# A change to a kernel

A Trainium2 kernel in Tile for eight cores. Each change is traced through the code before it is run; then its result is given, and at the end why.

## The inputs

From the reference program:

~~~python
D_MODEL = 1024
BATCH = 1
SEQ = 2048
DEPTH = 1
GRID_W = 64
CTX_LEN = 256
MLA_HEADS = 8
MLA_NOPE = 64
MLA_ROPE = 32
MLA_V = 64
Q_LORA = 256
KV_LORA = 128
MLA_WIDTH = MLA_HEADS * MLA_V
NA_HEADS = 8
NA_DIM = 64
NA_KR = 8
NA_KC = 16
NA_WIDTH = NA_HEADS * NA_DIM
ROPE_THETA = 10000.0
Q_BLOCK = 128
EPS = 1e-6
KV_SPLITS = (KV_LORA, MLA_ROPE, NA_WIDTH, NA_WIDTH)
Q_SPLITS = (Q_LORA, MLA_WIDTH, NA_WIDTH, NA_WIDTH, D_MODEL, D_MODEL)
KV_COLS = KV_LORA + MLA_ROPE + 2 * NA_WIDTH
IN_WIDTH = KV_COLS + Q_LORA + MLA_WIDTH + 2 * NA_WIDTH + 2 * D_MODEL
kernel_name = "hybrid_mla_natten_gated_dit_layer"
_drawn_inputs = setup_float32
def setup_float32(seed: int = 0) -> dict:
    key = jax.random.key(0)
    ks = jax.random.split(key, 20)
    n = jax.random.normal
    D = D_MODEL
    return {
        "x": n(ks[0], (BATCH, SEQ, D), jnp.float32),
        "c": n(ks[1], (BATCH, D), jnp.float32),
        "ctx": n(ks[2], (BATCH, CTX_LEN, D), jnp.float32),
        "c_ctx": n(ks[3], (D,), jnp.float32),
        "w_mod": n(ks[4], (DEPTH, D, 3 * D), jnp.float32) * (0.5 * D ** -0.5),
        "b_mod": n(ks[5], (DEPTH, 3 * D), jnp.float32) * 0.01,
        "norm_g": 1.0 + 0.05 * n(ks[6], (DEPTH, D), jnp.float32),
        "w_in": n(ks[7], (DEPTH, D, IN_WIDTH), jnp.float32) * D ** -0.5,
        "g_cq": 1.0 + 0.05 * n(ks[8], (DEPTH, Q_LORA), jnp.float32),
        "w_uq": n(ks[9], (DEPTH, Q_LORA, MLA_HEADS * (MLA_NOPE + MLA_ROPE)), jnp.float32) * Q_LORA ** -0.5,
        "g_ckv": 1.0 + 0.05 * n(ks[10], (DEPTH, KV_LORA), jnp.float32),
        "w_ukv": n(ks[11], (DEPTH, KV_LORA, MLA_HEADS * (MLA_NOPE + MLA_V)), jnp.float32) * KV_LORA ** -0.5,
        "rpb": 0.02 * n(ks[12], (DEPTH, NA_HEADS, 2 * NA_KR - 1, 2 * NA_KC - 1), jnp.float32),
        "w_oa": n(ks[13], (DEPTH, MLA_WIDTH, D), jnp.float32) * MLA_WIDTH ** -0.5,
        "w_ob": n(ks[14], (DEPTH, NA_WIDTH, D), jnp.float32) * NA_WIDTH ** -0.5,
        "w_out": n(ks[15], (DEPTH, D, D), jnp.float32) * D ** -0.5,
        "final_g": 1.0 + 0.05 * n(ks[16], (D,), jnp.float32),
    }
def setup_float32(seed=0):
    import zlib
    import numpy as np
    out = dict(_drawn_inputs(seed))
    spreads = {}
    factors = {'ctx': 6.11,
     'c_ctx': 2.781,
     'b_mod': 8.0,
     'norm_g': 8.0,
     'g_cq': 8.0,
     'w_uq': 6.605,
     'g_ckv': 8.0,
     'rpb': 64.0}
    for name, (base, spread) in spreads.items():
        noise = np.random.default_rng([zlib.crc32(name.encode()), seed]).standard_normal(out[name].shape)
        drawn = base * np.exp(spread * noise) if base else spread * noise
        out[name] = __import__('jax').numpy.asarray(drawn.astype(out[name].dtype))
    for name, factor in factors.items():
        out[name] = (out[name] * factor).astype(out[name].dtype)
    return out
def setup_inputs():
    return {k: jnp.asarray(v).astype(jnp.bfloat16) for k, v in setup_float32(0).items()}
~~~

## The kernel

This version passes the check below. Parts that the changes do not touch are left out, as marked.

~~~python
import contextlib
import ml_dtypes
import numpy as np
import concourse.bass as bass
import concourse.tile as tile
from concourse import mybir
from concourse.libnrt import PhysicalAddress, get_dma_mask_from_physical, logical_to_physical_core_id
F32, F16, BF = mybir.dt.float32, mybir.dt.float16, mybir.dt.bfloat16
AX = mybir.AxisListType
OP = mybir.AluOpType
AF = mybir.ActivationFunctionType
G8 = [list(range(8))]
ALL = ("core_a", "core_b", "hbm")
NEG = -1.0e30
C_CKV, C_KB, C_VB, C_CQ, C_ZA, C_QB, C_ZB, C_GA, C_GB = 0, 160, 672, 1184, 1440, 1952, 2464, 2976, 4000
def input_shard_spec():
    return {
        "x": (None, ALL, None),
        "ctx": (None, ALL, None),
        "w_mod": (None, None, ALL),
        "b_mod": (None, ALL),
        "rpb": (None, ALL, None, None),
    }
def to_rank0(logical, node):
    src = logical_to_physical_core_id(logical, node, trn_type="TRN2")
    dst = logical_to_physical_core_id(logical - logical % 8, node, trn_type="TRN2")
    return PhysicalAddress.from_phys(dst), get_dma_mask_from_physical(src, dst)
def rope_tables():
# ... lines 29 to 32 left out
    for r in range(8):
        t = r * 256 + np.arange(256)
        pos = np.stack([t // 64, t % 64])
        for p in range(32):
            h, b, j = p // 16, (p % 16) // 8, p % 8
            ang = (pos[h].astype(np.float32) * np.float32(freqs[j])).astype(np.float64)
            c, s = np.cos(ang), np.sin(ang) * (-1.0 if b == 0 else 1.0)
            kt[r, p, :256], kt[r, 32 + p, :256] = c, s
            kt[r, p, 256:] = 1.0
# ... lines 42 to 44 left out
def toeplitz_selector():
    e = np.zeros((32, 64, 64), np.float32)
    for kc in range(64):
        for w in range(64):
            o = kc - w + 15
            if 0 <= o < 31:
                e[o, kc, w] = 1.0
    return e
def column_mask():
    w = np.arange(64)
    c0 = np.clip(w - 8, 0, 48)
    kc = np.arange(64)
    ok = (kc[None, :] >= c0[:, None]) & (kc[None, :] < c0[:, None] + 16)
    return np.where(ok, 0.0, NEG).astype(np.float32)
def kernel(tc: tile.TileContext, ins: dict, outs: list) -> None:
# ... lines 60 to 66 left out
    quar_d = nc.inline_tensor(np.tile(np.eye(32, dtype=np.float32), (4, 4)), name="quarter")
# ... lines 68 to 70 left out
    def weave(*streams):
        units = []
        for si, (lst, lo, hi) in enumerate(streams):
            n = len(lst)
            units += [(lo + (hi - lo) * (i + 0.5) / n, si, i, f) for i, f in enumerate(lst)]
        for u in sorted(units, key=lambda u: u[:3]):
            u[3]()
    with contextlib.ExitStack() as es:
        ms = contextlib.ExitStack()
        EN = mybir.EngineType
        ms.enter_context(tc.manual_schedule(engines={EN.PE, EN.Pool, EN.Activation, EN.DVE}))
        cst = es.enter_context(tc.sbuf_pool(name="cst", bufs=1))
        w8 = es.enter_context(tc.sbuf_pool(name="w8", bufs=8))
        act = es.enter_context(tc.sbuf_pool(name="act", bufs=1))
        dr = es.enter_context(tc.tile_pool(name="dr", bufs=1, space=bass.MemoryType.DRAM))
# ... lines 86 to 92 left out
        def fill(shape, dt=F32):
            return ps_f.tile(shape, dt, name="f", tag="f")
        def side(shape, dt=F32):
            return ps_t.tile(shape, dt, name="st", tag="t")
        def after(dma, other):
            tc.add_manual_dep(
                dma.ins, other.ins.name,
                mybir.DependencyInfo(mybir.DependencyClass.Sync, mybir.DependencyReason.DATA), reason="DMA turn")
        turn, lag = [], [5]
        def queued(d, dep=None):
            if dep is not None:
                after(d, dep)
            if len(turn) >= lag[0]:
                after(d, turn[-lag[0]])
            turn.append(d)
        def loadw(name, c0, n, pool=None, dep=None):
            t = wp.tile([128, 8, n], BF, name=name) if pool is None else pool.tile([128, 8, n], BF, name="w8", tag="w8")
            for h in range(0, 8, 4):
                queued(nc.sync.dma_start(out=t[:, h : h + 4, :], in_=w_in[:, h : h + 4, c0 : c0 + n]), dep)
            return t
        sm = cst.tile([16, 128], BF, name="sm")
        sv = cst.tile([11, 128], BF, name="sv")
        sg = cst.tile([3, 128], BF, name="sg")
        idbf = cst.tile([128, 128], BF, name="idbf")
        id16 = cst.tile([128, 128], F16, name="id16")
        xt = act.tile([128, 2, 1024], BF, name="xt")
        ct = wp.tile([32, 1024], BF, name="ct")
        wm = wp.tile([128, 8, 384], BF, name="wm")
        rpbs = cst.tile([15, 31], BF, name="rpbs")
        sel = wp.tile([32, 64, 64], BF, name="sel")
        cmask = cst.tile([64, 64], F32, name="cmask")
        def row(ap):
            return ap.rearrange("(r f) -> r f", f=128)
        wmv = ins["w_mod"][0].rearrange("(k p) c -> p k c", p=128)
        epst = cst.tile([128, 1], F32, name="epst")
        nc.vector.memset(epst[:], 1e-6)
        pre = cst.tile([128, 2], F32, name="pre")
# ... lines 130 to 144 left out
        ones_bf = cst.tile([128, 512], BF, name="ones_bf")
        nc.vector.memset(ones_bf[:], 1.0)
        ones16 = cst.tile([128, 128], F16, name="ones16")
        nc.vector.memset(ones16[:], 1.0)
        mhalf = cst.tile([128, 3], F32, name="mhalf")
        nc.vector.memset(mhalf[:], -0.5)
        ssq = cst.tile([128, 3], F32, name="ssq")
        nc.vector.memset(ssq[:], 1.0)
        qT = act.tile([128, 2048], F16, name="qT")
        kT = act.tile([128, 2048], F16, name="kT")
        kTc = act.tile([128, 256], F16, name="kTc")
        V = act.tile([128, 18, 65], BF, name="V")
        nc.vector.memset(V[:, :, 64:65], 2.0)
        rpbT = cst.tile([32, 15], BF, name="rpbT")
# ... lines 159 to 163 left out
        def warm(n):
            p = fill([128, 512])
            for i in range(n):
                nc.tensor.matmul(p[:], ones_bf[:, 0:128], ones_bf[:], start=True, stop=True)
# ... lines 168 to 171 left out
        junk = wp.tile([128, 1024], BF, name="junk")
        junk2 = wp.tile([128, 1024], BF, name="junk2")
        th = cst.tile([128, 16], F32, name="th")
        sil = cst.tile([128, 16], F32, name="sil")
        sch = cst.tile([128, 2, 16], F16, name="sch")
# ... lines 177 to 180 left out
        rstd = cst.tile([128, 3], F32, name="rstd")
# ... lines 182 to 188 left out
        smt = cst.tile([128, 14], F32, name="smt")
        dg = cst.tile([128, 3, 128], F16, name="dg")
# ... lines 191 to 198 left out
        rstc = cst.tile([128, 1], F32, name="rstc")
# ... lines 200 to 203 left out
        modl = cst.tile([128, 3, 2], F32, name="modl")
# ... lines 205 to 208 left out
        ma = cst.tile([128, 8, 6], F32, name="ma")
# ... lines 210 to 217 left out
        wkr = wp.tile([128, 8, 64], BF, name="wkr")
# ... lines 219 to 226 left out
        for k in range(0, 8, 2):
            p = fill([128, 2, 256])
            for j in range(2):
                kc = slice((k + j) * 128, (k + j + 1) * 128)
                for t in range(2):
                    nc.tensor.matmul(
                        p[:, j, t * 128 : (t + 1) * 128], xt[:, t, kc], dg[:, t, :], start=True, stop=True
                    )
                xps.append(p[:, j, :])
        for k in range(8):
            nc.tensor.matmul(cxp[:, k, :], ct[:, k * 128 : (k + 1) * 128], dg[0:32, 2, 0:32], start=True, stop=True)
# ... lines 238 to 241 left out
        sa = cst.tile([128, 2, 8], F32, name="sa")
        ss_ = cst.tile([128, 2, 8], F32, name="ss_")
# ... lines 244 to 252 left out
        hT = act.tile([128, 8, 288], F16, name="hT")
        cxs = wp.tile([128, 8, 32], F32, name="cxs")
        def evac(kk, on_dve):
            if on_dve:
                nc.vector.tensor_scalar(
                    hT[:, kk, 0:256], xps[kk], sa[:, 0, kk : kk + 1], ss_[:, 0, kk : kk + 1], OP.mult, OP.add)
            else:
                nc.scalar.activation(
                    hT[:, kk, 0:256], xps[kk], AF.Identity, scale=sa[:, 0, kk : kk + 1], bias=ss_[:, 0, kk : kk + 1])
# ... lines 262 to 271 left out
        rpk = wp.tile([64, 288], F32, name="rpk")
        queued(nc.sync.dma_start(
            out=rpk[:], in_=ropek_d[bass.ds(pid, 1), :, :].rearrange("o p t -> (o p) t")), mod_sent)
        Wkb = loadw("Wkb", C_KB, 512, w8, mod_sent)
        wuqs = wp.tile([128, 2, 8, 96], BF, name="wuqs")
        queued(nc.sync.dma_start(
            out=wuqs[:], in_=ins["w_uq"][0].rearrange("(k p) (h c) -> p k h c", p=128, h=8)), mod_sent)
        wukv = wp.tile([128, 8, 128], BF, name="wukv")
        queued(nc.sync.dma_start(out=wukv[:], in_=ins["w_ukv"][0].rearrange("p (h c) -> p h c", h=8)), mod_sent)
        rpq = wp.tile([128, 2, 256], F32, name="rpq")
        queued(nc.sync.dma_start(
            out=rpq[:], in_=ropeq_d[bass.ds(pid, 1), :, :, :].rearrange("o p a t -> (o p) a t")), mod_sent)
        for t, d in ((rpbs, ins["rpb"][0, 0]), (sel, sel_d[:, :, :]), (cmask, mask_d[:, :])):
            queued(nc.sync.dma_start(out=t[:], in_=d), mod_sent)
        Wqb = loadw("Wqb", C_QB, 512, w8, mod_sent)
        lag[0] = 3
        Wvb = loadw("Wvb", C_VB, 512, w8, mod_sent)
        wuq = wp.tile([128, 2, 1024], BF, name="wuq")
        for k in range(2):
# ... lines 291 to 301 left out
        def proj(out_ap, W, c0, n, ntok):
            for k in range(8):
                nc.tensor.matmul(out_ap, W[:, k, c0 : c0 + n], hT[:, k, 0:ntok], start=(k == 0), stop=(k == 7))
        kbs = wp.tile([64, 8, 288], F16, name="kbs")
        qbs = wp.tile([64, 8, 256], F16, name="qbs")
        def na_proj(W, dst, n, c):
            p = fill([128, 512])
            proj(p[:, 0:n], W, c * 128, 128, n)
            scl = 0.125 if n == 256 else 1.0
            return lambda: (
                nc.scalar.activation(dst[:, 2 * c, :], p[0:64, 0:n], AF.Copy, scale=scl),
                nc.vector.tensor_scalar(dst[:, 2 * c + 1, :], p[64:128, 0:n], scl, None, op0=OP.mult),
            )
        sq = wp.tile([128, 3, 288], BF, name="sq")
        rk = wp.tile([128, 288], F32, name="rk")
        rq = wp.tile([128, 256], F32, name="rq")
        ckn = wp.tile([128, 288], F16, name="ckn")
        cqn = wp.tile([128, 2, 256], F16, name="cqn")
        ksend = wp.tile([96, 8, 288], F16, name="ksend")
        qsend = wp.tile([96, 8, 256], F16, name="qsend")
        kr1 = wp.tile([32, 288], F32, name="kr1")
        kr2 = wp.tile([32, 288], F32, name="kr2")
        ckp, krp, cqv = fill([128, 512]), fill([128, 512]), fill([128, 2, 256])
        for ts in (slice(0, 256), slice(256, 288)):
            for k in range(8):
                nc.tensor.matmul(ckp[:, ts], Wckv[:, k, 0:128], hT[:, k, ts], start=(k == 0), stop=(k == 7))
        nc.scalar.activation(sq[:, 0, :], ckp[:, 0:288], AF.Square)
        for j in range(2):
            proj(cqv[:, j, :], Wcq, j * 128, 128, 256)
        nc.scalar.activation(sq[:, 1:3, 0:256], cqv[:], AF.Square)
        nrm, nrq = side([128, 512]), side([128, 512])
        nc.tensor.matmul(nrm[:, 0:288], ones_bf[:, 0:128], sq[:, 0, :], start=True, stop=True)
        nc.scalar.activation(rk[:], nrm[:, 0:288], AF.Ln, scale=1.0 / 128, bias=epst[:])
        for k in range(8):
# ... lines 336 to 339 left out
        for j in range(2):
            nc.tensor.matmul(nrq[:, 0:256], ones_bf[:, 0:128], sq[:, 1 + j, 0:256], start=(j == 0), stop=(j == 1))
        nc.scalar.activation(rq[:], nrq[:, 0:256], AF.Ln, scale=1.0 / 256, bias=epst[:])
        nc.scalar.activation(rk[:], rk[:], AF.Exp, scale=-0.5)
# ... lines 344 to 363 left out
        SCL = float(96.0 ** -0.5)
        def upq(c0):
            p = fill([128, 2, 256])
            for j in range(2):
                for k in range(2):
                    nc.tensor.matmul(
                        p[:, j, :], wuq[:, k, c0 + j * 128 : c0 + j * 128 + 128], cqn[:, k, :], start=(k == 0), stop=(k == 1))
            return p
        def upk(h):
            p = fill([128, 512])
            for e in range(2):
                nc.tensor.matmul(
                    p[e * 64 : e * 64 + 64, 0:288], wukv[:, h + e, 0:64], ckn[:], start=True, stop=True)
            nc.scalar.copy(ksend[0:64, h, :], p[0:64, 0:288])
            nc.vector.tensor_copy(ksend[0:64, h + 1, :], p[64:128, 0:288])
        q1 = wp.tile([128, 2, 256], F32, name="q1")
        q2 = wp.tile([128, 2, 256], F32, name="q2")
        for h in range(0, 4, 2):
            upk(h)
        for i, (c0, qq) in enumerate(((512, q1), (768, q2))):
            nc.vector.tensor_tensor(
                qq[:], upq(c0)[:], rpq[:, i, :].unsqueeze(1).to_broadcast([128, 2, 256]), op=OP.mult)
# ... lines 386 to 392 left out
        for e in range(4):
            es_ = slice(e * 32, e * 32 + 32)
            (nc.gpsimd if e == 0 else nc.vector).tensor_tensor(q4[64:96, :, e, :], q1[es_, :, :], q2[es_, :, :], op=OP.add)
        for h in range(4, 8, 2):
            upk(h)
        tb2 = wp.tile([128, 14, 64], BF, name="tb2")
        def toep(hf):
            bp = fill([64, 32, 16])
            for kc in range(32):
                nc.tensor.matmul(bp[:, kc, 0:15], sel[:, hf * 32 + kc, :], rpbT[:], start=True, stop=True)
            cs = slice(hf * 32, hf * 32 + 32)
            def evac_():
                for par in range(2):
                    d0 = 1 - par
                    nc.vector.tensor_tensor(
                        tb2[par * 64 : par * 64 + 64, :, cs], bp[:, :, d0 : d0 + 14].rearrange("p c d -> p d c"),
                        cmask[:, cs].unsqueeze(1).to_broadcast([64, 14, 32]), op=OP.add)
            return evac_
        bt0 = toep(0)
        with tc.collective(replica_groups=G8, shared_outs=[qT[:], kT[:], kTc[:]], sems=1) as cc:
# ... lines 413 to 425 left out
            cc.wait_inc(s, n, acquire=[qT[:], kT[:], kTc[:]])
        Wza = loadw("Wza", C_ZA, 512, w8, x1_sent)
        Wzb = loadw("Wzb", C_ZB, 512, w8, x1_sent)
        Wgb = [loadw("Wgb", C_GB + j * 512, 512, w8, x1_sent) for j in range(2)]
        Wga = [loadw("Wga", C_GA, 512, w8, x1_sent)]
        vsend = wp.tile([128, 3, 8, 64], BF, name="vsend")
        vbs = wp.tile([128, 3, 8, 64], BF, name="vbs")
        def v_lat(t):
            n = 128 if t < 2 else 32
            vp = fill([128, 512])
            nc.tensor.matmul(vp[0:n, :], ckn[:, t * 128 : t * 128 + n], wukv[:, :, 64:128], start=True, stop=True)
            nc.scalar.copy(vsend[0:n, t, :, :], vp[0:n, :].rearrange("p (h f) -> p h f", h=8))
# ... lines 438 to 461 left out
        NV = [640, 512, 512, 512, 512]
        J0 = [2, 6, 4, 2, 0]
        btab = []
        def build_tables():
            for v in range(5):
                nr = NV[v] // 64
                t = cst.tile([128, NV[v] + 256], BF, name=f"btab{v}")
                nc.gpsimd.memset(t[:, NV[v] :], 0.0)
                tv = t[:, 0 : NV[v]].rearrange("p (r c) -> p r c", c=64)
                if v == 0:
# ... lines 472 to 475 left out
                    nc.gpsimd.tensor_copy(tv[64:128, 8, :], tb2[64:128, 10, :])
                else:
                    nc.gpsimd.tensor_copy(tv[:, :, :], tb2[:, J0[v] : J0[v] + nr, :])
                btab.append(t)
        kbT2 = act.tile([128, 2048], F16, name="kbT")
        qbT2 = act.tile([128, 2048], F16, name="qbT")
        kbTc2 = act.tile([128, 256], F16, name="kbTc")
        kbT, qbT, kbTc = kbT2[0:64, :], qbT2[0:64, :], kbTc2[0:64, :]
        Vn = act.tile([128, 18, 64], BF, name="Vn")
        vcd = dr.tile([8, 32, 64], BF, name="vcd")
        vnd = dr.tile([8, 32, 64], BF, name="vnd")
# ... lines 487 to 490 left out
        def s_stream(qd):
            cols = qT[:, qd * 512 : (qd + 1) * 512]
            mx = xtmp.tile([128, 4, 5], F32, name="mxa", bufs=2)
            mla[qd] = [mx, None, None]
            def main(i, o):
                s = fill([128, 512])
                nc.tensor.matmul(
                    s[:], cols[:, i * 128 : (i + 1) * 128], kT[:, o * 512 : o * 512 + 512], start=True, stop=True)
                nc.vector.tensor_reduce(mx[:, i, o : o + 1], s[:], axis=AX.X, op=OP.max)
            def ctxp(i2):
                s = fill([128, 512])
                for j in range(2):
                    i = i2 * 2 + j
                    nc.tensor.matmul(
                        s[:, j * 256 : j * 256 + 256], cols[:, i * 128 : (i + 1) * 128], kTc[:, :], start=True, stop=True)
                nc.vector.tensor_reduce(
                    mx[:, i2 * 2 : i2 * 2 + 2, 4], s[:].rearrange("p (i k) -> p i k", i=2), axis=AX.X, op=OP.max)
            us = [lambda i=i, o=o: main(i, o) for i in range(4) for o in range(4)]
            us += [lambda i2=i2: ctxp(i2) for i2 in range(2)]
            return us
        s0 = s_stream(0)
        weave((s0[:9], 0.0, 1.0), ([lambda t=t: v_nb(t) for t in range(3)], 0.0, 1.0))
        outs2 = [V[:], vcd[:], qbT, kbT, kbTc, Vn[:], vnd[:]]
        with tc.collective(replica_groups=G8, shared_outs=outs2, sems=1) as cc:
# ... lines 515 to 543 left out
        tmp = es.enter_context(tc.sbuf_pool(name="tmp", bufs=2, reuse_waits="tile"))
        Wga.append(loadw("Wga", C_GA + 512, 512, w8))
        def loadrows(ap):
            t = w8.tile([128, 4, 1024], BF, name="w8", tag="w8")
            for h in range(2):
                queued(nc.sync.dma_start(
                    out=t[:, 2 * h : 2 * h + 2, :], in_=ap[h * 256 : h * 256 + 256, :].rearrange("(k p) c -> p k c", p=128)))
            return t
# ... lines 552 to 554 left out
        fg = cst.tile([128, 512], BF, name="fg")
# ... lines 556 to 559 left out
        fgq = cst.tile([128, 256], BF, name="fgq")
# ... lines 561 to 564 left out
        quar = cst.tile([128, 128], F32, name="quar")
        queued(nc.sync.dma_start(out=quar[:], in_=quar_d[:, :]))
        half = cst.tile([128, 128], F32, name="half")
# ... lines 568 to 571 left out
        szT = late.tile([128, 2, 4, 256], BF, name="szT")
        tg = late.tile([128, 2, 8, 256], F16, name="tg")
        zlate = []
        def gate_z(br, W, c):
            p = fill([128, 2, 256])
            for j in range(2):
                proj(p[:, j, :], W, (c * 2 + j) * 128, 128, 256)
            tz = tmp.tile([128, 512], F32, name="tz", bufs=1)
            pf = p[:].rearrange("p a f -> p (a f)")
            nc.scalar.activation(tz[:], pf, AF.Tanh, scale=0.5)
            zlate.append(lambda: nc.vector.scalar_tensor_tensor(
                szT[:, br, c * 2 : c * 2 + 2, :].rearrange("p a f -> p (a f)"), tz[:], 1.0, pf, OP.add, OP.mult))
        def gate_g(br, W, c):
            p = fill([128, 2, 256])
            for j in range(2):
                proj(p[:, j, :], W[c // 2], ((c % 2) * 2 + j) * 128, 128, 256)
            nc.scalar.activation(
                tg[:, br, c * 2 : c * 2 + 2, :].rearrange("p a f -> p (a f)"),
                p[:].rearrange("p a f -> p (a f)"), AF.Tanh, scale=0.5)
        gbc = cst.tile([128, 1024], F32, name="gbc")
        gd = tmp.tile([128, 8, 128], F16, name="gd", bufs=1)
        gh = cst.tile([128, 8], F32, name="gh")
# ... lines 594 to 597 left out
        def gate_bc(hf):
            gp = fill([128, 512])
            for j in range(4):
                nc.tensor.matmul(gp[:, j * 128 : (j + 1) * 128], ones16[:], gd[:, hf * 4 + j, :], start=True, stop=True)
            nc.scalar.copy(gbc[:, hf * 512 : hf * 512 + 512], gp[:])
        def gate_fold(i):
            hs = slice((i % 2) * 512, (i % 2) * 512 + 512)
            w = wout[i // 8][:, (i // 2) % 4, hs]
            nc.gpsimd.tensor_tensor(w, w, gbc[:, hs], op=OP.mult)
        osA = act.tile([64, 3, 8, 64], BF, name="osA")
        orA = act.tile([64, 3, 8, 64], BF, name="orA")
        osL = act.tile([32, 2, 8, 64], BF, name="osL")
        orL = act.tile([32, 2, 8, 64], BF, name="orL")
        osB = act.tile([128, 2, 8, 64], BF, name="osB")
        orB = act.tile([128, 2, 8, 64], BF, name="orB")
        yB = late.tile([128, 8, 256], BF, name="yB")
        na = {}
        def na_geom(i):
            R, c = i % 8, i // 8
            p_ = 2 * R + c
            var = {0: 1, 1: 2, 14: 3, 15: 4}.get(p_, 0)
            t0 = {0: 0, 1: 0, 14: 12, 15: 12}.get(p_, p_ - 2)
            return R, c, p_, var, t0, NV[var]
        def na_s(i, part):
            if part == 0:
                for e in range(2):
                    na[i + e] = [fill([128, 512]), None]
            else:
                for e in range(2):
                    na[i + e][1] = fill([128, 512])
# ... lines 628 to 638 left out
            for e in range(2):
                R, c, p_, var, t0, nw = na_geom(i + e)
                n = nw + 256
                if part == 0:
                    lg = tmp.tile([128, 896], F32, name="lg", bufs=3)
                    mx = tmp.tile([128, 2], F32, name="mx", bufs=3)
# ... lines 645 to 651 left out
                nm = tmp.tile([128, 1], F32, name="nm", bufs=3)
                nc.vector.tensor_scalar(nm[:], mx[:, 1:2], -1.0, None, op0=OP.mult)
                na[i + e] = [lg, nm]
        def na_e(i):
            n = na_geom(i)[5] + 256
            lg, nm = na[i]
            pr = tmp.tile([128, 896], BF, name="pr", bufs=3)
            rs = tmp.tile([128, 1], F32, name="rs", bufs=5)
            nc.scalar.activation(pr[:, 0:n], lg[:, 0:n], AF.Exp, bias=nm[:], accum_out=rs[:])
            na[i] = [pr, rs]
        def na_t(i):
            R, c, p_, var, t0, nw = na_geom(i)
            pr, rs = na[i]
            nt = nw // 128
            tp = fill([128, 7, 128], BF)
            for j in range(nt + 2):
                nc.tensor.transpose(tp[:, j, :], pr[:, j * 128 : (j + 1) * 128], idbf[:])
            pt = tmp.tile([128, 7, 128], BF, name="pt")
            nc.scalar.copy(pt[:, 0 : nt + 2, :], tp[:, 0 : nt + 2, :])
            na[i] = [pt, rs]
        def na_v(i):
            R, c, p_, var, t0, nw = na_geom(i)
            pt, rs = na.pop(i)
            nt = nw // 128
            on = fill([128, 64])
            for j in range(nt + 2):
                vt = t0 + j if j < nt else 16 + j - nt
                nc.tensor.matmul(on[:], pt[:, j, :], Vn[:, vt, :], start=(j == 0), stop=(j == nt + 1))
            ri = tmp.tile([128, 1], F32, name="ri")
            nc.vector.reciprocal(ri[:], rs[:])
            nc.vector.tensor_scalar(osB[:, c, R, :], on[:], ri[:], 0.5, OP.mult, OP.mult)
        def na_stream(lo, hi):
            us = []
            def unit(f, i):
                if lo <= i < hi:
                    us.append(lambda: f(i))
            for i in range(lo, hi + 4, 2):
                unit(lambda i: na_s(i, 0), i)
                unit(na_v, i - 4)
                unit(na_t, i - 2)
                unit(lambda i: na_s(i, 1), i)
                unit(na_v, i - 3)
                unit(na_t, i - 1)
# ... lines 695 to 697 left out
        def fin(qd):
            mx = mla[qd][0]
            m1 = tmp.tile([128, 4], F32, name="m1")
            nc.vector.tensor_reduce(m1[:], mx[:], axis=AX.X, op=OP.max)
            m16 = tmp.tile([128, 4], F16, name="m16")
            nc.vector.tensor_scalar(m16[:], m1[:], -1.0 / 256, None, op0=OP.mult)
            mt = fill([128, 512])
            for i in range(4):
                nc.tensor.matmul(
                    mt[:, i * 128 : (i + 1) * 128], m16[:, i : i + 1].to_broadcast([128, 128]), id16[:],
                    start=True, stop=True)
            nc.vector.tensor_copy(qT[96:97, qd * 512 : (qd + 1) * 512], mt[96:97, :])
        def t_stream(qd):
            cols = qT[:, qd * 512 : (qd + 1) * 512]
            st_ = {}
            def score(kt):
                st = side([128, 512])
                lk = kT[:, kt * 128 : (kt + 1) * 128] if kt < 16 else kTc[:, (kt - 16) * 128 : (kt - 15) * 128]
                nc.tensor.matmul(st[:], lk, cols, start=True, stop=True)
                pt = tmp.tile([128, 512], BF, name="pta", bufs=4)
                nc.scalar.activation(pt[:], st[:], AF.Exp)
                st_[kt] = pt
            def value(kt):
                if kt == 0:
                    mla[qd][1] = ps_o.tile([128, 4, 65], F32, name="oacc", tag="o")
                o_ = mla[qd][1]
                pt = st_.pop(kt)
                for i in range(4):
                    nc.tensor.matmul(
                        o_[:, i, :], pt[:, i * 128 : (i + 1) * 128], V[:, kt, :],
                        start=(kt == 0 and i == 0), stop=(kt == 17), skip_group_check=True)
                if kt == 17:
                    ri = tmp.tile([128, 4], F32, name="ria")
                    nc.vector.reciprocal(ri[:], o_[:, :, 64])
                    ov = osA[:, qd, :, :].rearrange("t (i e) f -> t i e f", e=2)
                    for e in range(2):
                        mark["os"] = nc.vector.tensor_tensor(
                            ov[:, :, e, :], o_[e * 64 : e * 64 + 64, :, 0:64],
                            ri[e * 64 : e * 64 + 64, :].unsqueeze(2).to_broadcast([64, 4, 64]), op=OP.mult)
            def step(k):
                if k < 18:
                    score(k)
                if k >= 2:
                    value(k - 2)
            return [lambda k=k: step(k) for k in range(20)]
        def t_half(h):
            cols = qT[:, 1536:2048].rearrange("p (r h t) -> p h r t", r=8, h=2)[:, h, :, :]
            st_ = {}
            def score(j):
                st = side([128, 2, 256])
                for e in range(2):
                    kt = 2 * j + e
                    lk = kT[:, kt * 128 : (kt + 1) * 128] if kt < 16 else kTc[:, (kt - 16) * 128 : (kt - 15) * 128]
                    nc.tensor.matmul(
                        st[:, e, :].rearrange("p (r t) -> p r t", r=8), lk, cols, start=True, stop=True)
                pt = tmp.tile([128, 2, 256], BF, name="pta", bufs=4)
                nc.scalar.activation(pt[:], st[:], AF.Exp)
                st_[j] = pt
            def value(j):
                if j == 0:
                    st_["o"] = ps_o.tile([128, 2, 65], F32, name="oacc", tag="o") if h == 0 else fill([128, 2, 65])
                o_ = st_["o"]
                pt = st_.pop(j)
                for e in range(2):
                    kt = 2 * j + e
                    for i in range(2):
                        nc.tensor.matmul(
                            o_[:, i, :], pt[:, e, i * 128 : (i + 1) * 128], V[:, kt, :],
                            start=(kt == 0 and i == 0), stop=(kt == 17), skip_group_check=True)
                if j == 8:
                    ri = tmp.tile([128, 2], F32, name="ria")
                    nc.vector.reciprocal(ri[:], o_[:, :, 64])
                    ov = osL[:, h, :, :].rearrange("t (i e) f -> t i e f", e=4)
                    for e in range(4):
                        mark["os"] = nc.vector.tensor_tensor(
                            ov[:, :, e, :], o_[e * 32 : e * 32 + 32, :, 0:64],
                            ri[e * 32 : e * 32 + 32, :].unsqueeze(2).to_broadcast([32, 2, 64]), op=OP.mult)
            def step(k):
                if k < 9:
                    score(k)
                if k >= 2:
                    value(k - 2)
            return [lambda k=k: step(k) for k in range(11)]
        def send_back(src, dst, c, i):
            n = tail.remote_dma_broadcast_einops(
                dst[:, c, :, :], src[:, c, :, :], remote_sem=tail.sems[i], rearrange="R p S f -> S p R f")
            tail.wait_inc(tail.sems[i], n, acquire=[dst[:, c, :, :]])
        def exchange_back(src, dst, c):
            with tc.collective(replica_groups=G8, shared_outs=[dst[:, c, :, :]], sems=1) as cc:
                n = cc.remote_dma_broadcast_einops(
                    dst[:, c, :, :], src[:, c, :, :], remote_sem=cc.sems[0], rearrange="R p S f -> S p R f")
                cc.wait_inc(cc.sems[0], n, acquire=[dst[:, c, :, :]])
        def b_stream(c):
            oz = tmp.tile([128, 4, 128], BF, name="ozb", bufs=2)
            cs = slice(c * 128, (c + 1) * 128)
            def tr():
                tp = fill([128, 4, 128], BF)
                sv = orB[:, c, :, :].rearrange("p h f -> p (h f)")
                for j in range(4):
                    nc.tensor.transpose(tp[:, j, :], sv[:, j * 128 : (j + 1) * 128], idbf[:])
                nc.vector.tensor_tensor(oz[:], tp[:], szT[:, 1, :, cs], op=OP.mult)
            def mm(j4):
                p = fill([128, 4, 128])
                for j in range(4):
                    jj = j4 * 4 + j
                    for k in range(4):
                        nc.tensor.matmul(
                            p[:, j, :], wob[:, k, jj * 128 : (jj + 1) * 128], oz[:, k, :], start=(k == 0), stop=(k == 3))
                nc.vector.scalar_tensor_tensor(
                    yB[:, j4 * 4 : j4 * 4 + 4, cs], tg[:, 1, j4 * 4 : j4 * 4 + 4, cs], 1.0, p[:], OP.add, OP.mult)
            return [tr] + [lambda j=j: mm(j) for j in range(2)]
        def o_stream(b_):
            big = b_ < 3
            nt = 64 if big else 32
            t0 = b_ * 64 if big else 192 + (b_ - 3) * 32
            nj = 128 // nt
            wd = 1024 // nj
            ts = slice(t0, t0 + nt)
            src = orA[:, b_, :, :] if big else orL[:, b_ - 3, :, :]
            fgt, sel_ = (fg, half) if big else (fgq, quar)
            d = {}
            def u0():
                tp = fill([128, 4, nt], BF)
                sv = src.rearrange("p h f -> p (h f)")
                for j in range(4):
                    nc.tensor.transpose(tp[:, j, :], sv[:, j * 128 : (j + 1) * 128], idbf[0:nt, 0:nt])
                d["oz"] = tmp.tile([128, 4, nt], BF, name=f"oz{nt}")
                nc.vector.tensor_tensor(d["oz"][:], tp[:], szT[:, 0, :, ts], op=OP.mult)
                d["yT"] = tmp.tile([128, 8, nt], BF, name=f"yT{nt}")
            def u1(hf):
                oz, yT = d["oz"], d["yT"]
                p = fill([128, 4, nt])
                for j in range(4):
                    for k in range(4):
                        nc.tensor.matmul(
                            p[:, j, :], woa[:, k, (hf * 4 + j) * 128 : (hf * 4 + j + 1) * 128], oz[:, k, :],
                            start=(k == 0), stop=(k == 3))
                t = tmp.tile([128, 4, nt], F32, name=f"yt{nt}")
                nc.vector.scalar_tensor_tensor(
                    t[:], tg[:, 0, hf * 4 : hf * 4 + 4, ts], 1.0, p[:], OP.add, OP.mult)
                nc.vector.tensor_tensor(yT[:, hf * 4 : hf * 4 + 4, :], t[:], yB[:, hf * 4 : hf * 4 + 4, ts], op=OP.add)
            def u2(part):
                yT = d["yT"]
                if part == 0:
                    d["p"] = fill([128, wd])
                p = d["p"]
                b = t0 % 128
                for k in range(5) if part == 0 else range(5, 9):
                    for j in range(nj):
                        cs = slice(j * wd, j * wd + wd)
                        if k == 0:
                            w, v = idbf[:, b : b + nt], xt[:, t0 // 128, cs]
                        else:
                            w, v = yT[:, k - 1, :], wout[(k - 1) // 4][:, (k - 1) % 4, cs]
                        nc.tensor.matmul(
                            p[j * nt : j * nt + nt, :], w, v, start=(k == 0), stop=(k == 8), tile_position=(0, j * nt))
            def sq():
                jk = tmp.tile([128, wd], BF, name="jk", bufs=1)
                d["so"] = tmp.tile([128, 1], F32, name="so")
                nc.scalar.activation(jk[:], d["p"][:], AF.Square, accum_out=d["so"][:])
            def pf():
                d["pf"] = tmp.tile([128, wd], F32, name="pf", bufs=2)
                nc.vector.tensor_tensor(d["pf"][:], d["p"][:], fgt[:], op=OP.mult)
            def u3():
                sp = fill([128, 1])
                nc.tensor.matmul(sp[:], sel_[:], d["so"][:], start=True, stop=True)
                rv = tmp.tile([128, 1], F32, name="rv")
                nc.vector.tensor_scalar(rv[:], sp[:], 1.0 / 1024, 1e-6, OP.mult, OP.add)
                d["rr"] = tmp.tile([128, 1], F32, name="rr")
                nc.gpsimd.tensor_tensor(d["rr"][:], rv[:], mhalf[:, 0:1], op=OP.pow)
            def res():
                d["res"] = tmp.tile([128, wd], BF, name="res")
                if b_ in (2, 3):
                    mark["res"] = nc.scalar.activation(d["res"][:], d["pf"][:], AF.Copy, scale=d["rr"][:])
                else:
                    mark["res"] = nc.vector.tensor_scalar(d["res"][:], d["pf"][:], d["rr"][:], None, op0=OP.mult)
            def send():
                for arm in tc.SwitchCoreId([EN.Pool], n=256):
                    pa, mask = to_rank0(arm.logical, arm.node_id_4)
                    rank = arm.logical % 8
                    tail.remote_dma(
                        gs[b_][:, rank, :], d["res"][:], remote_sem=tail.sems[3 + b_], pid=pa.pnc, routing_id=pa.rid,
                        dma_engine_mask=mask)
                    if rank == 0:
                        n = sum(bin(to_rank0(arm.logical + k, arm.node_id_4)[1]).count("1") for k in range(8))
                        tail.wait_inc(tail.sems[3 + b_], n, acquire=[gs[b_]])
            def out(late=None, parts=None):
                g = gs[b_]
                ov = outs[0][0].rearrange("(r x) d -> x r d", r=8)
                for j in range(nj) if parts is None else parts:
                    d_ = nc.sync.dma_start(
                        out=ov[ts, :, j * wd : j * wd + wd], in_=g[j * nt : j * nt + nt, :, :])
                    if late is not None:
                        after(d_, mark[late])
            return dict(u0=u0, u10=lambda: u1(0), u11=lambda: u1(1), u20=lambda: u2(0), u21=lambda: u2(1), sq=sq, pf=pf,
                        u3=u3, res=res, send=send, out=out)
        gz = [lambda b=b, W=W, c=c: gate_z(b, W, c) for b, W in ((0, Wza), (1, Wzb)) for c in range(2)]
        gb = [lambda hf=hf: gate_bc(hf) for hf in range(2)]
        gg = [lambda b=b, W=W, c=c: gate_g(b, W, c) for b, W in ((1, Wgb), (0, Wga)) for c in range(4)]
        gf = [lambda k=k: gate_fold(k) for k in range(16)]
        def zpop():
            while zlate:
                zlate.pop(0)()
        weave((s0[9:], 0.0, 0.65), (gz[:3], 0.0, 1.0), ([zpop] * 2, 0.3, 0.95))
        fin(0)
        zpop()
        ms.close()
        ms.enter_context(tc.manual_schedule(engines={EN.PE, EN.Pool}))
        gs = []
        def make_gs():
            for i in range(4):
                g = w8.tile([128, 8, 512], BF, name="w8", tag="w8")
                nc.gpsimd.memset(g[:], 0.0)
                if i < 3:
                    gs.append(g[:])
                else:
                    g2 = g[:].rearrange("p r d -> p (r d)").rearrange("p (h r d) -> p h r d", h=2, r=8)
                    gs.extend([g2[:, 0, :, :], g2[:, 1, :, :]])
        def at(t, f):
            return ([f], t, t)
        def pick(o, names):
            return [o[n] for n in names.split()]
        def run(o, names):
            for n in names.split():
                o[n]()
        o0 = o_stream(0)
        nas = na_stream(0, 16)
        weave(
            at(-0.02, gz[3]), at(-0.01, zpop),
            (t_stream(0), 0.0, 1.06), (t_stream(1), 1.0, 2.06), (t_stream(2), 2.0, 3.0),
            (s_stream(1), -0.06, 0.84), (s_stream(2), 0.94, 1.84), (s_stream(3), 1.9, 2.78),
            at(0.92, lambda: fin(1)), at(1.92, lambda: fin(2)), at(2.88, lambda: fin(3)),
            (nas, 0.0, 2.55), (gb, 0.2, 0.4), (gg, 0.15, 2.6), (gf, 0.9, 1.9),
            at(1.09, lambda: exchange_back(osA, orA, 0)), at(1.63, lambda: exchange_back(osB, orB, 0)),
            at(2.09, lambda: exchange_back(osA, orA, 1)), at(2.58, lambda: exchange_back(osB, orB, 1)),
            at(2.65, make_gs), (b_stream(0), 2.45, 2.6),
            (pick(o0, "u0 u10 u11 u20 u21 sq pf u3 res"), 2.7, 3.0))
        ms.close()
        es.enter_context(tc.manual_schedule(engines={EN.PE, EN.Pool, EN.Activation, EN.DVE}))
        o1, o2, o3, o4 = (o_stream(i) for i in range(1, 5))
        tail = es.enter_context(tc.collective(
            replica_groups=G8, shared_outs=[orA[:, 2, :, :], orL[:, 0, :, :], orL[:, 1, :, :]] + gs, sems=8))
        send_back(osA, orA, 2, 0)
        o0["send"]()
        mid = (b_stream(1) + pick(o1, "u0 u10 u11") + [o0["out"]] + pick(o1, "u20 u21 sq pf u3 res send out")
               + pick(o2, "u0 u10 u11 u20"))
        weave(
            (t_half(0), 0.0, 0.5), at(0.501, lambda: send_back(osL, orL, 0, 1)), (t_half(1), 0.47, 1.0),
            (mid, 0.0, 0.97))
        send_back(osL, orL, 1, 2)
        run(o3, "u0")
        run(o2, "u21 sq pf u3")
        run(o3, "u10 u11")
        run(o2, "res send")
        run(o3, "u20 u21 sq pf u3")
        run(o4, "u0 u10 u11")
        run(o3, "res send")
        o2["out"](None, (0,))
        run(o4, "u20 u21 sq pf u3 res send")
        o2["out"]("res", (1,))
        run(o3, "out")
        run(o4, "out")
~~~

## The check

Each version is built for the chip and then run in the instruction-level simulator with its race detector on. The run must end, and the outputs must be finite and agree with the reference within bounds. A version can fail by a data race, a semaphore race, a deadlock, NaN or inf, wrong values, a read of memory that it has not written, or a refusal by the build. The simulator fills memory that was never written with NaN and refuses most reads of bytes that still belong to an earlier tile. Tile gives a tile its slot at its first write; tiles of one tag take their slots in the order in which the code first writes them, while other ready work may be reordered; a deadlock over slots is found when the kernel is built.

## Change 1, to the kernel above

~~~diff
--- before.py
+++ after.py
@@ -904,15 +904,14 @@
         ms.close()
         ms.enter_context(tc.manual_schedule(engines={EN.PE, EN.Pool}))
         gs = []
-        def make_gs():
-            for i in range(4):
-                g = w8.tile([128, 8, 512], BF, name="w8", tag="w8")
-                nc.gpsimd.memset(g[:], 0.0)
-                if i < 3:
-                    gs.append(g[:])
-                else:
-                    g2 = g[:].rearrange("p r d -> p (r d)").rearrange("p (h r d) -> p h r d", h=2, r=8)
-                    gs.extend([g2[:, 0, :, :], g2[:, 1, :, :]])
+        def make_gs(i):
+            g = w8.tile([128, 8, 512], BF, name="w8", tag="w8")
+            nc.gpsimd.memset(g[:], 0.0)
+            if i < 3:
+                gs.append(g[:])
+            else:
+                g2 = g[:].rearrange("p r d -> p (r d)").rearrange("p (h r d) -> p h r d", h=2, r=8)
+                gs.extend([g2[:, 0, :, :], g2[:, 1, :, :]])
         def at(t, f):
             return ([f], t, t)
         def pick(o, names):
@@ -927,18 +926,18 @@
             (t_stream(0), 0.0, 1.06), (t_stream(1), 1.0, 2.06), (t_stream(2), 2.0, 3.0),
             (s_stream(1), -0.06, 0.84), (s_stream(2), 0.94, 1.84), (s_stream(3), 1.9, 2.78),
             at(0.92, lambda: fin(1)), at(1.92, lambda: fin(2)), at(2.88, lambda: fin(3)),
-            (nas, 0.0, 2.55), (gb, 0.2, 0.4), (gg, 0.15, 2.6), (gf, 0.9, 1.9),
+            (nas, 0.0, 2.55), (gb, 0.2, 0.4), (gg, 0.15, 2.4), (gf, 0.9, 1.9),
             at(1.09, lambda: exchange_back(osA, orA, 0)), at(1.63, lambda: exchange_back(osB, orB, 0)),
             at(2.09, lambda: exchange_back(osA, orA, 1)), at(2.58, lambda: exchange_back(osB, orB, 1)),
-            at(2.65, make_gs), (b_stream(0), 2.45, 2.6),
-            (pick(o0, "u0 u10 u11 u20 u21 sq pf u3 res"), 2.7, 3.0))
+            *[at(t, lambda i=i: make_gs(i)) for i, t in enumerate((0.72, 1.27, 1.97, 2.34))], (b_stream(0), 2.45, 2.6),
+            (pick(o0, "u0 u10 u11 u20 u21 sq pf u3"), 2.7, 3.0))
         ms.close()
         es.enter_context(tc.manual_schedule(engines={EN.PE, EN.Pool, EN.Activation, EN.DVE}))
         o1, o2, o3, o4 = (o_stream(i) for i in range(1, 5))
         tail = es.enter_context(tc.collective(
             replica_groups=G8, shared_outs=[orA[:, 2, :, :], orL[:, 0, :, :], orL[:, 1, :, :]] + gs, sems=8))
         send_back(osA, orA, 2, 0)
-        o0["send"]()
+        run(o0, "res send")
         mid = (b_stream(1) + pick(o1, "u0 u10 u11") + [o0["out"]] + pick(o1, "u20 u21 sq pf u3 res send out")
                + pick(o2, "u0 u10 u11 u20"))
         weave(
~~~

### Trace

1. The diff, in order.
 - `make_gs` becomes `make_gs(i)`: one w8-tag tile and one Pool memset per call.
 - `gg` ends at 2.4 instead of 2.6, which moves the eight `gate_g` units (f tag, reads of Wgb and Wga, writes of `tg`).
 - `at(2.65, make_gs)` becomes four calls at 0.72, 1.27, 1.97 and 2.34.
 - o0's list loses `res`, so eight units now fill 2.7 to 3.0.
 - `run(o0, "res send")` places o0's `res` after the entry of `tail` and after `send_back(osA, orA, 2, 0)`.

2. Shape of the new calls. `at(t, f)` gives `([f], t, t)`, and weave places that unit at t. The lambda binds `i=i`, so the calls run with i = 0, 1, 2, 3 in time order. `gs` receives one entry for each of i = 0, 1, 2 and two for i = 3, which is five entries in the order that `gs[b_]` indexes. `shared_outs=... + gs` is evaluated after the weave, when the list is complete. The sort key `u[:3]` has a unique (si, i) pair, so no functions are compared.

3. Slots of tag w8. `w8` has 8 buffers. Every printed tile is 8 KiB per partition: [128, 8, 512] and [128, 4, 1024], both bf16. The tiles are first written in the order Wkb, Wqb, Wvb, Wza, Wzb, Wgb0, Wgb1, Wga0, Wga1, then the row-loaded two wout, wob and woa (those lines are left out; their uses show four such operands), then four g tiles. Can g0 get a slot at 0.72? After `gz[3]` at -0.02, Wza and Wzb are finished. Live are Wgb0, Wgb1, Wga0, Wga1, woa, wob, wout0 and wout1, which is eight. So each g tile needs one gate weight to be released, and the placement of `gg` decides.

4. `gg` by hand. The span is 2.25 over 8 units, so unit i sits at 0.15 + 0.28125(i + 0.5): 0.291, 0.572, 0.853, 1.134, 1.416, 1.697, 1.978, 2.259. The list is Wgb with c = 0..3, then Wga with c = 0..3, and `W[c // 2]` gives Wgb0 to units 0 and 1, Wgb1 to 2 and 3, Wga0 to 4 and 5, Wga1 to 6 and 7. The last uses are therefore 0.572, 1.134, 1.697 and 2.259. The memsets at 0.72, 1.27, 1.97 and 2.34 each follow one of these. At the old end of 2.6 the last unit would have been at 2.447, after 2.34; the changed bound resolves that.

5. Can a memset wait on something behind it? Pool and PE are in code order in this section. The memset of g0 waits for PE's matmuls of unit 1, which stand earlier in code. Those need hT, the Wgb0 load and an f bank, whose earlier users are earlier work for ACT or DVE. No PE unit before 2.259 needs a Pool instruction placed after the memset that waits for it. The folds at 0.9 to 1.9 follow g0's memset, but their consumers are `u20` and `u21` past 2.8. No cycle is visible in the printed lines.

6. Could a g memset overwrite a weight still being read? The release of the old tile depends on all its accessors, which for Wgb0 are its loads and `proj` matmuls. `gate_g`'s activation reads PSUM, not the weight. The memset as first write carries the slot wait, so weights and g are ordered.

7. Interaction with collectives. Memsets of g1 and g2 now fall among `exchange_back` calls (1.09, 1.63, 2.09, 2.58). Their shared outputs are only `orA` and `orB` slices, so no remote write targets g there. Can a peer's result arrive in g on rank 0 before its memset? Remote writes to g happen only in `send`, within `tail`, whose `shared_outs` names all of gs and which is entered after all four memsets in code. All memsets come earlier than before, so the tie between memset and opening is kept. Peers' memsets of g also wait only on their own earlier PE work, so no cross-core cycle arises from the memsets.

8. Gate outputs. `tg[:, 1]` comes from units 0 to 3, ending at 1.134, and `b_stream(0)` reads it from 2.45. `tg[:, 0]` is complete in code at 2.259, and `u10` reads it past 2.7. The writers precede the readers, and their tile dependencies stand.

9. New spacing of o0: 0.0375 per unit. `u0` is at 2.719, `u10` 2.756, `u11` 2.794, `u20` 2.831, `u21` 2.869, `sq` 2.906, `pf` 2.944, `u3` 2.981. `u20` holds an f bank until `sq` and `pf` have read it, and `fin(3)` at 2.88 takes another. Could the tag run out? Before, `u21` was at 2.85, `fin(3)` at 2.88 and `sq` at 2.883, so the order was the same. The size of `ps_f` is left out, but `ckp, krp, cqv` are three f tiles live together, so two live tiles fit. s_stream(3) ends before 2.78. This closes.

10. The moved `res`. For b_ = 0 the branch is `nc.vector.tensor_scalar(d["res"][:], d["pf"][:], d["rr"][:], None, op0=OP.mult)`. Its inputs are SBUF tiles: `pf` written by DVE, `rr` by the Pool `pow` in `u3`, both in code before `tail`. The next tiles of `pf`, `rr` and `res` belong to o1, two buffers each, so o0's are not displaced. The `res` tag order remains o0, o1, o2, o3, o4.

11. Does moving `res` behind `send_back` create a hang? `send_back` issues its transfer and a `wait_inc` acquiring `orA[:, 2]`; the `res` operands do not touch that. Even if the wait held Pool, the `pow` was issued ahead of it. The Trainium skill's architecture page says that each engine has its own instruction stream, so DVE can run `res` meanwhile. The Trainium skill also says of VectorE that same-engine issue order does not make a read-after-write safe; the dependency on `pf` and the cross-engine one on `rr` are tracked through tile accesses, since these are ordinary tile reads. `send` then reads `d["res"]` after its writer in code, as o1's `res send` does inside `tail`. No DVE instruction before `res` waits on o0's `send`.

12. `mark["res"]` is overwritten by o1 to o4; its only reader, `o2["out"]("res", (1,))`, follows o4's `res`. The semaphores `tail.sems[3 + b_]` and their counts are unchanged.

13. Weighing. The riskiest new access is the early memset of a g tile over a gate weight's slot. It is covered by `gg` ending at 2.4, which puts each weight's last `proj` before the matching memset, and by the slot release. The left-out lines of na_s and na_stream could only matter through f-tag order, where the moved `gate_g` units are self-contained: one tile, one reader. No fault was found, so the forecast is that the version passes.

Verdict before the run: it passes the check (chance of passing: 90 in 100).

### Result

The version passed the check.

## Why change 1 passed

A near version read memory that it had not written, or went out of bounds:

~~~text
concourse.bass_interp.WorkerFailure: Worker process crashed during simulation: 5 (exit code 1)
Worker 5 raised RuntimeError: Attempt to read data for sbuf tensor w8_2329 (id: 283) accessed memory that's potentially conflicting with
- w8_576 (line 109, id: 70)
~~~

From that version to this one:

~~~diff
--- before.py
+++ after.py
@@ -905,13 +905,12 @@
         ms.enter_context(tc.manual_schedule(engines={EN.PE, EN.Pool}))
         gs = []
-        def make_gs():
-            for i in range(4):
-                g = w8.tile([128, 8, 512], BF, name="w8", tag="w8")
-                nc.gpsimd.memset(g[:, 0, 0:1], 0.0)
-                if i < 3:
-                    gs.append(g[:])
-                else:
-                    g2 = g[:].rearrange("p r d -> p (r d)").rearrange("p (h r d) -> p h r d", h=2, r=8)
-                    gs.extend([g2[:, 0, :, :], g2[:, 1, :, :]])
+        def make_gs(i):
+            g = w8.tile([128, 8, 512], BF, name="w8", tag="w8")
+            nc.gpsimd.memset(g[:], 0.0)
+            if i < 3:
+                gs.append(g[:])
+            else:
+                g2 = g[:].rearrange("p r d -> p (r d)").rearrange("p (h r d) -> p h r d", h=2, r=8)
+                gs.extend([g2[:, 0, :, :], g2[:, 1, :, :]])
         def at(t, f):
             return ([f], t, t)
@@ -928,8 +927,8 @@
             (s_stream(1), -0.06, 0.84), (s_stream(2), 0.94, 1.84), (s_stream(3), 1.9, 2.78),
             at(0.92, lambda: fin(1)), at(1.92, lambda: fin(2)), at(2.88, lambda: fin(3)),
-            (nas, 0.0, 2.55), (gb, 0.2, 0.4), (gg, 0.15, 2.6), (gf, 0.9, 1.9),
+            (nas, 0.0, 2.55), (gb, 0.2, 0.4), (gg, 0.15, 2.4), (gf, 0.9, 1.9),
             at(1.09, lambda: exchange_back(osA, orA, 0)), at(1.63, lambda: exchange_back(osB, orB, 0)),
             at(2.09, lambda: exchange_back(osA, orA, 1)), at(2.58, lambda: exchange_back(osB, orB, 1)),
-            at(2.65, make_gs), (b_stream(0), 2.45, 2.6),
+            *[at(t, lambda i=i: make_gs(i)) for i, t in enumerate((0.72, 1.27, 1.97, 2.34))], (b_stream(0), 2.45, 2.6),
             (pick(o0, "u0 u10 u11 u20 u21 sq pf u3"), 2.7, 3.0))
         ms.close()
~~~

The easiest place to break is the receive buffers on cores other than rank 0. `send` writes `gs[b_][:, rank, :]` only at rank 0, through `to_rank0`. Yet `out` runs on every core, and its `nc.sync.dma_start` reads `g[j * nt : j * nt + nt, :, :]`. On the other seven cores `nc.gpsimd.memset(g[:], 0.0)` is the only writer of those bytes.

The near version wrote `g[:, 0, 0:1]`: one element in each partition, out of 8 × 512 = 4096. That first write gave `g` a slot that an earlier tile had held, and the rest still belonged to that tile. The run stopped on worker 5, on a read of `w8_2329` conflicting with `w8_576`. The message names no reading instruction. It places `w8_576` at line 109, which is the tile call in `loadw`, so that is a weight. It gives no line for `w8_2329`, but the `g` tiles are the only printed `w8` tiles that were not written whole, and the printed reads of them are the DMAs in `out`.

Restoring `g[:]` writes every byte on every core. The kernel before the change called the same full memset at 2.65, as late as the near version's, and passed, so the times are not the fault. The rule, that most reads of bytes that still belong to an earlier tile are refused, comes from the check, and the message shows it applied.

The move to four earlier times holds separately. The last `gate_g` uses, at 0.572, 1.134, 1.697 and 2.259, precede the memsets at 0.72, 1.27, 1.97 and 2.34.

On a chip. No chip run of this version is shown, and a pass in the simulator leaves that open.

The trace in hindsight. The forecast was right. Steps 3, 4 and 6 closed the slot question, and their counts stand on recount. The trace never asked who reads `g` on the seven cores that receive nothing, so the full-width memset, the line the near run turns on, was left untested; step 7 stopped at writes into rank 0. Step 7 also names only g1 and g2 as falling among the `exchange_back` calls; the memset of g3 at 2.34 lies between those at 2.09 and 2.58 too, and the same argument covers it.

Step 8 is false in "`b_stream(0)` reads it from 2.45": its units sit at 2.475, 2.525 and 2.575, the first is `tr`, and `tg` is first read at 2.525, still after 1.134.

Step 9 leans on `ckp, krp, cqv` being live together, partly in left-out lines. Step 11's doubt about the wait holding Pool is settled by the tools: that `wait_inc` executes nothing. The pass settles the slot and deadlock doubts for the build and simulator.

To carry over. When the initialisation of a receive buffer is moved or narrowed in a kernel where only one core receives but all cores read the buffer out, check on a non-receiving core that every byte read was written by that initialisation.
